# A change to a kernel

A Trainium2 kernel in Tile for eight cores. Each change is traced through the code before it is run; then its result is given, and at the end why.

## The inputs

From the reference program:

~~~python
D_MODEL = 1024
BATCH = 1
SEQ = 512
DEPTH = 1
DEC_BATCH = 1
DEC_SEQ = 1024
PAST_LEN = 128
GRID_W = 64
NA_HEADS = 8
NA_HEAD_DIM = D_MODEL // 16
NA_WIDTH = NA_HEADS * NA_HEAD_DIM
NA_KH_MAX = 8
NA_KW = 16
GLA_HEADS = 4
GLA_KEY_WIDTH = D_MODEL // 4
GLA_VAL_WIDTH = D_MODEL // 2
GLA_DK = GLA_KEY_WIDTH // GLA_HEADS
GLA_DV = GLA_VAL_WIDTH // GLA_HEADS
GLA_GATE_RANK = 16
GLA_GATE_NORMALIZER = 16.0
GLA_CHUNK = 16
D_FF = 4 * D_MODEL
RMS_EPS = 1e-6
IN_WIDTHS = (NA_WIDTH, NA_WIDTH, NA_WIDTH, GLA_KEY_WIDTH, GLA_KEY_WIDTH, GLA_VAL_WIDTH, GLA_VAL_WIDTH, GLA_GATE_RANK, GLA_GATE_RANK, D_MODEL, D_MODEL)
D_IN = sum(IN_WIDTHS)
kernel_name = 'hybrid_na_gla_encoder'
_first_inputs = setup_float32
_narrow_inputs = setup_float32
~~~

The reference program's inputs, by name, type and shape, before any split over the cores:

~~~text
x_prompt: bfloat16 [1, 512, 1024]
x_sample: bfloat16 [1, 1024, 1024]
norm_mix_g: bfloat16 [1, 1024]
w_in: bfloat16 [1, 1024, 5152]
b_in: bfloat16 [1, 5152]
na_rpb: bfloat16 [1, 8, 15, 31]
gk_fwd_w: bfloat16 [1, 16, 256]
gk_fwd_b: bfloat16 [1, 256]
gk_bwd_w: bfloat16 [1, 16, 256]
gk_bwd_b: bfloat16 [1, 256]
gla_norm_g: bfloat16 [1, 128]
w_br_na: bfloat16 [1, 512, 1024]
w_br_gla: bfloat16 [1, 512, 1024]
w_out: bfloat16 [1, 1024, 1024]
norm_mlp_g: bfloat16 [1, 1024]
w_up: bfloat16 [1, 1024, 4096]
w_down: bfloat16 [1, 4096, 1024]
norm_final_g: bfloat16 [1024]
~~~

## The kernel

This version passes the check below.

~~~python
import concourse.bass as bass
import concourse.tile as tile
from concourse import mybir
from concourse.masks import make_identity
BF = mybir.dt.bfloat16
F32 = mybir.dt.float32
ACT = mybir.ActivationFunctionType
OP = mybir.AluOpType
AX = mybir.AxisListType
EPS = 1e-6
NEG = -1.0e30
ALL = ("core_a", "core_b", "hbm")
def input_shard_spec():
    return {
        "x_prompt": (None, ALL, None),
        "x_sample": (None, ALL, None),
        "na_rpb": (None, ALL, None, None),
        "gk_fwd_w": (None, None, ("core_a", "core_b")),
        "gk_bwd_w": (None, None, ("core_a", "core_b")),
        "gk_fwd_b": (None, ("core_a", "core_b")),
        "gk_bwd_b": (None, ("core_a", "core_b")),
    }
class InOrder:
    def __init__(self, tc, eng):
        self.tc, self.eng = tc, eng
    def __getattr__(self, name):
        call = getattr(self.eng, name)
        def run(*a, **k):
            return self.tc.keep_in_program_order(call(*a, **k))
        return run
def kernel(tc, ins, outs):
    nc = tc.nc
    PE, DV, SC, GP, SY = nc.tensor, nc.vector, nc.scalar, nc.gpsimd, nc.sync
    groups = [list(range(8))]
    cst = tc.tile_pool(name="cst", bufs=1)
    wp = tc.tile_pool(name="wp", bufs=4)
    sb_cm = tc.tile_pool(name="sb", bufs=1)
    rot_cm = tc.tile_pool(name="rot", bufs=2)
    psp = tc.tile_pool(name="psp", bufs=1, space=bass.MemoryType.PSUM)
    dr = tc.tile_pool(name="dr", bufs=1, space=bass.MemoryType.DRAM)
    with cst as cst, wp as wp, psp as psp, dr as dr:
        sb = sb_cm.__enter__()
        rot = rot_cm.__enter__()
        def mmps():
            return psp.tile([128, 512], F32, name="mm", bufs=2)
        def tpps():
            return psp.tile([128, 1024], BF, name="tp", bufs=2)
        def atps():
            return psp.tile([128, 512], F32, name="at", bufs=4)
        V = rot.tile([128, 128], BF, name="P", tag="P", bufs=3)
        xs = rot.tile([128, 1024], BF, name="ee", bufs=5)
        xp = rot.tile([64, 1024], BF, name="ee", bufs=5)
        b = ins["b_in"]
        gw = cst.tile([32, 128], BF, name="gw")
        def rows(t):
            return t.rearrange("o (n w) -> (o n) w", w=128)
        V2 = rot.tile([128, 128], BF, name="P", tag="P", bufs=3)
        idn = cst.tile([128, 128], BF, name="idn")
        SC.preload_act_table_set("softplus")
        SY.dma_start(out=xs[:], in_=ins["x_sample"][0])
        SY.dma_start(out=xp[:], in_=ins["x_prompt"][0])
        GP.dma_start(out=V[0:8, :], in_=rows(ins["norm_mix_g"][0:1, :]))
        GP.dma_start(out=V[8:32, :], in_=rows(b[0:1, 0:3072]))
        make_identity(nc, idn[:])
        DV.memset(V2[32:64, :], 0.0)
        DV.memset(gw[:], 0.0)
        mhalf = cst.tile([128, 1], F32, name="mhalf")
        GP.memset(mhalf[:], -0.5)
        hist = []
        def wdma(out, in_):
            d = SY.dma_start(out=out, in_=in_)
            if len(hist) >= 3:
                tc.add_manual_dep(d.ins, hist[-3].ins.name, mybir.DependencyInfo(mybir.DependencyClass.Sync, mybir.DependencyReason.DATA), reason="pace")
            hist.append(d)
            if len(hist) >= 15:
                for _ in range(min(3, len(brs))):
                    rk, p, off, dr_ = brs.pop(0)
                    SY.dma_start(out=bia[rk][p * 16:(p + 1) * 16, :, off:off + 256],
                                 in_=bass.AP(t1.tensor, t1.offset + dr_ * 32, [[rl, 16], [480, 3], [1, 256]]))
        w_in = ins["w_in"][0]
        def load8(u, src, c0):
            for h_ in range(2):
                wdma(u[:, 4 * h_:4 * h_ + 4, :], src[512 * h_:512 * h_ + 512, c0:c0 + 512].rearrange("(k p) c -> p k c", p=128))
        def as4(u):
            return u.rearrange("p k c -> p (k c)").rearrange("p (k c) -> p k c", k=4)
        def load4(u, src):
            for h_ in range(2):
                wdma(as4(u)[:, 2 * h_:2 * h_ + 2, :], src[256 * h_:256 * h_ + 256, :].rearrange("(k p) c -> p k c", p=128))
        def wunit():
            return wp.tile([128, 2, 8, 512], BF, name="w")
        rl = 1440
        T1 = dr.tile([16, rl], BF, name="T1")
        ngt = rot.tile([16, rl], BF, name="fd", bufs=4)
        DV.memset(ngt[:], NEG)
        t1 = T1[:]
        rps = ins["na_rpb"][0, 0]
        def t1_put(c0, n, bk, off, cstep, idx, sstep):
            SY.dma_start(out=bass.AP(t1.tensor, t1.offset + c0 * rl + bk * 480 + off, [[32, 15], [rl + cstep, n], [1, 16]]),
                         in_=bass.AP(rps.tensor, rps.offset + idx, [[31, 15], [sstep, n], [1, 16]]))
        bia = [cst.tile([128, 3, 256 if i == 0 else 384], BF, name=f"bia{i}") for i in range(3)]
        DV.memset(bia[1][:], NEG)
        DV.memset(bia[2][:], NEG)
        ua, ub, uc = wunit(), wunit(), wunit()
        ulr = cst.tile([128, 8, 32], BF, name="ulr")
        SY.dma_start(out=ulr[:], in_=w_in[:, 3072:3104].rearrange("(k p) c -> p k c", p=128))
        load8(ua[:, 0], w_in, 1536)
        SY.dma_start(out=T1[:], in_=ngt[:])
        SY.dma_start(out=gw[0:16, 0:64], in_=ins["gk_fwd_w"][0])
        SY.dma_start(out=gw[16:32, 64:128], in_=ins["gk_bwd_w"][0])
        load8(ua[:, 1], w_in, 2048)
        t1_put(0, 8, 0, 0, 0, 15, -1)
        load8(ub[:, 0], w_in, 1024)
        t1_put(8, 8, 0, 0, 1, 7, 0)
        load8(ub[:, 1], w_in, 0)
        t1_put(0, 16, 1, 0, 1, 7, 0)
        load8(uc[:, 0], w_in, 512)
        t1_put(0, 8, 2, 8, 1, 7, 0)
        load8(uc[:, 1], w_in, 2560)
        t1_put(8, 8, 2, 16, 0, 7, -1)
        ug = []
        brs = []
        for r in range(8):
            brs.append((0, r, 0, 7 - r))
        for r in range(16):
            dr_, rs_ = (7 - r, 0) if r < 5 else ((3, r - 4) if r < 13 else (15 - r, 8))
            brs.append((1 + r // 8, r % 8, (rs_ - 4 * (r // 8)) * 32, dr_))
        for i in range(2):
            u = wunit()
            for j in range(2):
                load8(u[:, j], w_in, 3104 + 512 * i + 1024 * j)
            ug.append(u)
        ubr = wunit()
        for i, n in enumerate(("w_br_na", "w_br_gla")):
            load4(ubr[:, i], ins[n][0])
        uo = wunit()
        for i in range(2):
            load8(uo[:, i], ins["w_out"][0], 512 * i)
        uup = []
        for i in range(2):
            u = wunit()
            for j in range(2):
                load8(u[:, j], ins["w_up"][0], 1024 * i + 512 * j)
            uup.append(u)
        ones = cst.tile([128, 128], BF, name="ones")
        GP.memset(ones[:], 1.0)
        epsc = cst.tile([128, 1], F32, name="epsc")
        GP.memset(epsc[:], EPS)
        P1z = sb.tile([128, 12, 128], BF, name="P1z")
        P2z = sb.tile([128, 12, 128], BF, name="P2z")
        D1z = sb.tile([128, 12, 2, 128], BF, name="D1z")
        D2z = sb.tile([128, 12, 2, 128], BF, name="D2z")
        St = sb.tile([128, 12, 64], F32, name="St")
        Sfz = sb.tile([128, 12, 64], BF, name="Sfz")
        Sbz = sb.tile([128, 12, 64], BF, name="Sbz")
        DV.memset(P1z[:, :, 0:64], 0.0)
        DV.memset(P2z[:, :, 64:128], 0.0)
        DV.memset(Sfz[64:128], 0.0)
        def norm_tok(x, n):
            junk = rot.tile([128, 1024], BF, name="fd", bufs=4)
            ss = rot.tile([128, 1], F32, name="ss")
            SC.activation(out=junk[:n], in_=x[:], func=ACT.Square, accum_out=ss[:n])
            ms = rot.tile([128, 1], F32, name="ms")
            DV.tensor_scalar(out=ms[:n], in0=ss[:n], scalar1=1.0 / 1024, scalar2=EPS, op0=OP.mult, op1=OP.add)
            rs = rot.tile([128, 1], F32, name="rs")
            GP.tensor_tensor(out=rs[:n], in0=ms[:n], in1=mhalf[:n], op=OP.pow)
            un = rot.tile([128, 1024], BF, name="ee", bufs=5)
            DV.tensor_scalar(out=un[:n], in0=x[:], scalar1=rs[:n], scalar2=None, op0=OP.mult)
            return un
        uns = norm_tok(xs, 128)
        unp = norm_tok(xp, 64)
        GP.dma_start(out=V2[32:33, 0:32], in_=b[0:1, 3072:3104])
        GP.dma_start(out=V2[33:34, 0:64], in_=ins["gk_fwd_b"][0:1, :])
        GP.dma_start(out=V2[33:34, 64:128], in_=ins["gk_bwd_b"][0:1, :])
        GP.dma_start(out=V2[34:35, :], in_=ins["gla_norm_g"][0:1, :])
        GP.dma_start(out=V2[0:16, :], in_=rows(b[0:1, 3104:5152]))
        GP.dma_start(out=V2[16:24, :], in_=rows(ins["norm_mlp_g"][0:1, :]))
        GP.dma_start(out=V2[24:32, :], in_=ins["norm_final_g"].rearrange("(n w) -> n w", w=128))
        rmask = cst.tile([128, 4, 128], BF, name="rmask")
        DV.memset(rmask[:], 1.0)
        DV.memset(rmask[:, :, 0:1], 0.0)
        vps = tpps()
        PE.transpose(vps[:, 0:32], V[0:32, :], idn[0:32, 0:32])
        col = cst.tile([128, 96], F32, name="col")
        DV.tensor_copy(out=col[:, 0:32], in_=vps[:, 0:32])
        hb = cst.tile([128, 16], F32, name="hb")
        gn05 = cst.tile([128, 1], F32, name="gn05")
        ngkb = cst.tile([128, 1], F32, name="ngkb")
        uT = cst.tile([128, 8, 192], BF, name="uT")
        xT = cst.tile([128, 8, 192], BF, name="xT")
        def tok_to_feat(ts, tp_, evac):
            pvs = [tpps()[:].rearrange("p (k t) -> p k t", k=4) for _ in range(2)]
            for k in range(8):
                PE.transpose(pvs[k // 4][:, k % 4, 64:192], ts[:, k * 128:(k + 1) * 128], idn[:])
            for k in range(8):
                PE.transpose(pvs[k // 4][:, k % 4, 0:64], tp_[:64, k * 128:(k + 1) * 128], idn[:64, :64])
            for hf in range(2):
                evac(hf, pvs[hf])
        def ev_u(hf, pv):
            for k in range(4):
                kk = hf * 4 + k
                if k % 2 == 0:
                    DV.tensor_scalar(out=uT[:, kk, :], in0=pv[:, k, 0:192], scalar1=col[:, kk:kk + 1], scalar2=None, op0=OP.mult)
                else:
                    SC.activation(out=uT[:, kk, :], in_=pv[:, k, 0:192], func=ACT.Copy, scale=col[:, kk:kk + 1])
        def ev_x(hf, pv):
            SC.copy(out=xT[:, hf * 4:hf * 4 + 4, :], in_=pv[:, :, 0:192])
        tok_to_feat(uns, unp, ev_u)
        tok_to_feat(xs, xp, ev_x)
        vps = tpps()
        PE.transpose(vps[:, 0:64], V2[0:64, :], idn[0:64, 0:64])
        DV.tensor_copy(out=col[:, 32:96], in_=vps[:, 0:64])
        DV.tensor_scalar(out=hb[:], in0=col[:, 32:48], scalar1=0.5, scalar2=None, op0=OP.mult)
        DV.tensor_scalar(out=gn05[:], in0=col[:, 66:67], scalar1=0.5, scalar2=None, op0=OP.mult)
        DV.tensor_scalar(out=ngkb[:], in0=col[:, 65:66], scalar1=-1.0, scalar2=None, op0=OP.mult)
        alt = [0]
        def pjps():
            alt[0] += 1
            return (mmps if alt[0] % 2 else atps)()
        def proj(ps, lhs):
            for k in range(8):
                PE.matmul(ps, lhsT=lhs(k), rhs=uT[:, k, :], start=k == 0, stop=k == 7)
        sA = sb.tile([128, 8, 2, 192], BF, name="sA", tag="a6")
        sQ = sb.tile([128, 8, 192], BF, name="sQ", tag="sq")
        sL = sb.tile([32, 192], BF, name="sL")
        RA = sb.tile([128, 2, 1536], BF, name="RA")
        RQ = sb.tile([128, 1536], BF, name="RQ")
        RL = sb.tile([32, 1536], BF, name="RL", tag="rl")
        SEGS = ((0, 64, 0, 512), (64, 192, 512, 1536))
        pz = pjps()
        proj(pz[0:32, 0:192], lambda k: ulr[:, k, :])
        DV.tensor_scalar(out=sL[:], in0=pz[0:32, 0:192], scalar1=col[0:32, 64:65], scalar2=None, op0=OP.add)
        with tc.collective(replica_groups=groups, shared_outs=[RL[:]], sems=1) as cc:
            (r0,) = cc.sems
            n_ = 0
            for a0, a1, b0, b1 in SEGS:
                n_ += cc.remote_dma_broadcast_einops(RL[:, b0:b1].rearrange("p (r t) -> p r t", r=8), sL[:, a0:a1], remote_sem=r0, repeat="R p t -> S p R t")
            cc.wait_inc(r0, n_, acquire=[RL[:]])
        GP.memset(St[:], 0.0)
        GP.memset(Sbz[0:64], 0.0)
        for t in (D1z, D2z):
            GP.memset(t[:, :, 0, 64:128], 0.0)
            GP.memset(t[:, :, 1, 0:64], 0.0)
        def half_evac(eng, out, pz, a, bcol, scale):
            ap = pz[a * 64:a * 64 + 64, 0:192]
            bc_ = col[a * 64:a * 64 + 64, bcol:bcol + 1]
            if len(out.shape) == 3:
                ap = ap.unsqueeze(1).to_broadcast([64, out.shape[1], 192])
            if eng is SC and scale == 1.0:
                SC.activation(out=out, in_=ap, func=ACT.Identity, bias=bc_)
            else:
                eng.tensor_scalar(out=out, in0=ap, scalar1=bc_, scalar2=scale, op0=OP.add, op1=OP.mult)
        for j in range(4):
            pz = pjps()
            proj(pz[:, 0:192], lambda k: ua[:, 0, k, j * 128:(j + 1) * 128])
            for a in range(2):
                g = 2 * (j % 2) + a
                pr = slice(0, 64) if j < 2 else slice(64, 128)
                half_evac(DV if j < 2 else SC, sA[pr, 2 * g:2 * g + 2, 0, :], pz, a, 20 + j, 0.125 if j < 2 else 1.0)
        def proj_v(u, i):
            for j in range(4):
                pz = pjps()
                proj(pz[:, 0:192], lambda k: u[:, k, j * 128:(j + 1) * 128])
                for a in range(2):
                    half_evac((DV, SC)[a], sA[i * 64:i * 64 + 64, 2 * j + a, 1, :], pz, a, (16, 24)[i] + j, 1.0)
        proj_v(ua[:, 1], 1)
        def ftile():
            return rot.tile([128, 1536], F32, name="fd", bufs=4)
        def etile():
            return rot.tile([128, 1536], BF, name="ee", bufs=5)
        def v12(t):
            return t[:].rearrange("p (n t) -> p n t", t=128)
        def v24(t):
            return t[:].rearrange("p (n t) -> p n t", t=64)
        def bc(t, n):
            return t[:].unsqueeze(2).to_broadcast([128, t.shape[1], n])
        sp_ = ftile()
        for j in range(3):
            pz = atps()
            sl = slice(j * 512, (j + 1) * 512)
            PE.matmul(pz[:, :], lhsT=gw[:], rhs=RL[:, sl], start=True, stop=True)
            SC.activation(out=sp_[:, sl], in_=pz[:], func=ACT.Softplus, scale=-1.0, bias=ngkb[:])
        tc.keep_in_program_order(SC.preload_act_table_set("exp_and_others"))
        proj_v(ub[:, 0], 0)
        with tc.collective(replica_groups=groups, shared_outs=[RA[:]], sems=1) as cc:
            (r0,) = cc.sems
            n_ = 0
            for a0, a1, b0, b1 in SEGS:
                n_ += cc.remote_dma_broadcast_einops(RA[:, :, b0:b1].rearrange("p a (r t) -> p a r t", r=8), sA[:, :, :, a0:a1], remote_sem=r0, rearrange="R p S a t -> S p a R t")
            cc.wait_inc(r0, n_, acquire=[RA[:]])
        X = ftile()
        for j in range(3):
            sl = slice(j * 512, (j + 1) * 512)
            DV.tensor_tensor_scan(out=X[:, sl], data0=rmask[:].rearrange("p n t -> p (n t)"), data1=sp_[:, sl], initial=0.0, op0=OP.mult, op1=OP.add)
        bT = sb.tile([128, 12], F32, name="bT")
        bM = sb.tile([128, 12], F32, name="bM")
        bD = sb.tile([128, 24], F32, name="bD")
        dc = sb.tile([128, 12], F32, name="dc")
        GP.tensor_copy(out=bT[:], in_=v12(X)[:, :, 127])
        GP.tensor_copy(out=bM[:], in_=v12(X)[:, :, 63])
        GP.tensor_copy(out=bD[:], in_=v24(X)[:, :, 31])
        DV.tensor_tensor(out=X[64:128, :], in0=X[64:128, :], in1=sp_[64:128, :], op=OP.subtract)
        f2 = ftile()
        DV.tensor_tensor(out=v12(f2), in0=v12(X), in1=bc(bT, 128), op=OP.subtract)
        f = ftile()
        GP.tensor_tensor(out=v24(f), in0=v24(X), in1=bc(bD, 64), op=OP.subtract)
        for i in range(2):
            for j in range(4):
                pz = pjps()
                u = (ub[:, 1], uc[:, 0])[i]
                proj(pz[:, 0:192], lambda k: u[:, k, j * 128:(j + 1) * 128])
                for a in range(2):
                    half_evac((DV, SC)[i], sQ[i * 64:i * 64 + 64, 2 * j + a, :], pz, a, 8 + 4 * i + j, (0.125, 1.0)[i])
        with tc.collective(replica_groups=groups, shared_outs=[RQ[:]], sems=1) as cc:
            (r0,) = cc.sems
            n_ = 0
            for a0, a1, b0, b1 in SEGS:
                n_ += cc.remote_dma_broadcast_einops(RQ[:, b0:b1].rearrange("p (r t) -> p r t", r=8), sQ[:, :, a0:a1], remote_sem=r0, rearrange="R p S t -> S p R t")
            cc.wait_inc(r0, n_, acquire=[RQ[:]])
        trif = cst.tile([128, 128], BF, name="trif")
        trib = cst.tile([128, 128], BF, name="trib")
        GP.affine_select(out=trif[:], in_=ones[:], pattern=[[1, 128]], compare_op=OP.is_ge, fill=0.0, base=0, channel_multiplier=-1)
        GP.affine_select(out=trib[:], in_=ones[:], pattern=[[-1, 128]], compare_op=OP.is_ge, fill=0.0, base=0, channel_multiplier=1)
        PE, DV, SC = InOrder(tc, PE), InOrder(tc, DV), InOrder(tc, SC)
        sil = cst.tile([128, 4, 192], BF, name="sil")
        tg = cst.tile([128, 8, 2, 192], BF, name="tg")
        held = []
        def silu(g, gg, tt):
            DV.scalar_tensor_tensor(out=sil[:, g, :], in0=tt[:], scalar=1.0, in1=gg[:], op0=OP.add, op1=OP.mult)
        fc = [0]
        def gates():
            for g in range(4):
                fc[0] += 1
                pz = pjps() if fc[0] <= 12 else mmps()
                proj(pz[:, 0:192], lambda k: uc[:, 1, k, g * 128:(g + 1) * 128])
                gg = rot.tile([128, 192], F32, name="gg")
                DV.tensor_scalar(out=gg[:], in0=pz[:, 0:192], scalar1=col[:, 28 + g:29 + g], scalar2=None, op0=OP.add)
                tt = rot.tile([128, 192], BF, name="tt")
                SC.activation(out=tt[:], in_=gg[:], func=ACT.Tanh, scale=0.5)
                held.append((g, gg, tt))
                if len(held) > 1:
                    silu(*held.pop(0))
                yield
            silu(*held.pop(0))
            for i in range(2):
                for j in range(2):
                    for f in range(4):
                        fc[0] += 1
                        pz = pjps() if fc[0] <= 12 else mmps()
                        proj(pz[:, 0:192], lambda k: ug[i][:, j, k, f * 128:(f + 1) * 128])
                        ff = i * 4 + f
                        SC.activation(out=tg[:, ff, j, :], in_=pz[:, 0:192], func=ACT.Tanh, scale=0.5, bias=hb[:, j * 8 + ff:j * 8 + ff + 1])
                        yield
        QK1, vv = RA[:, 0], RA[:, 1]
        QK2 = sb.tile([128, 1536], BF, name="QK2", tag="q2")
        sB = sb.tile([64, 8, 192], BF, name="sB")
        RB = sb.tile([64, 8, 192], BF, name="RB")
        nao = cst.tile([128, 4, 192], BF, name="nao")
        glo = cst.tile([128, 4, 192], BF, name="glo")
        P1 = sb.tile([128, 1536], BF, name="P1", tag="rl")
        P2 = sb.tile([128, 1536], BF, name="P2")
        vT = sb.tile([128, 12, 64], BF, name="vT")
        kT = sb.tile([128, 12, 128], BF, name="kT")
        keep = {}
        def gla():
            fm = ftile()
            GP.tensor_tensor(out=v12(fm)[:, :, 0:64], in0=v12(X)[:, :, 0:64], in1=bc(bM, 64), op=OP.subtract)
            e1, e2, ed1, ed2, em = [etile() for _ in range(5)]
            q1v = QK1.rearrange("p (n t) -> p n t", t=128)
            def tr(src, dst, c0):
                for h0 in (0, 8):
                    n = min(8, 12 - h0)
                    ps = tpps()
                    pv = ps[:].rearrange("p (n t) -> p n t", t=128)
                    for j in range(n):
                        PE.transpose(pv[:, j, :], src[:, (h0 + j) * 128:(h0 + j + 1) * 128], idn[:])
                    SC.copy(out=dst[:, h0:h0 + n, :], in_=pv[:, 0:n, c0:c0 + 64])
            def dz(e, dst, src):
                for hf in range(2):
                    sl = slice(hf * 64, hf * 64 + 64)
                    DV.tensor_tensor(out=dst[:, :, hf, sl], in0=src[:, :, sl], in1=v12(e)[:, :, sl], op=OP.mult)
            def states(lo, L):
                ps = atps()
                pv = ps[:].rearrange("p (n t) -> p n t", t=64)
                for i in range(L - 1):
                    nf, nb_ = lo + i, lo + L - 1 - i
                    PE.matmul(pv[0:64, i, :], lhsT=kT[:, nf, 0:64], rhs=vT[:, nf, :], start=True, stop=True)
                    PE.matmul(pv[64:128, i, :], lhsT=kT[:, nb_, 64:128], rhs=vT[:, nb_, :], start=True, stop=True)
                DV.tensor_copy(out=St[:, lo + 1, :], in_=pv[:, 0, :])
                for i in range(1, L - 1):
                    DV.scalar_tensor_tensor(out=St[:, lo + i + 1, :], in0=St[:, lo + i, :], scalar=dc[:, lo + i:lo + i + 1], in1=pv[:, i, :], op0=OP.mult, op1=OP.add)
            SC.activation(out=e1[:], in_=X[:], func=ACT.Exp, scale=-1.0 / 16)
            DV.tensor_tensor(out=v12(fm)[:, :, 64:128], in0=bc(bM, 64), in1=v12(X)[:, :, 64:128], op=OP.subtract)
            SC.activation(out=e2[:], in_=f2[:], func=ACT.Exp, scale=1.0 / 16)
            yield
            DV.tensor_scalar(out=f[:], in0=f[:], scalar1=640.0, scalar2=-640.0, op0=OP.min, op1=OP.max)
            DV.tensor_copy(out=dc[0:64, :], in_=bT[0:64, :])
            for lo, L in ((0, 4), (4, 8)):
                DV.tensor_copy(out=dc[64:128, lo:lo + L], in_=bT[64:128, lo:lo + L][:, ::-1])
            DV.tensor_copy(out=QK2[0:64, :], in_=QK1[64:128, :])
            DV.tensor_copy(out=QK2[64:128, :], in_=QK1[0:64, :])
            SC.activation(out=ed1[:], in_=f[:], func=ACT.Exp, scale=-1.0 / 16)
            yield
            DV.tensor_tensor(out=P1[:], in0=QK1, in1=e1[:], op=OP.mult)
            SC.activation(out=ed2[:], in_=f[:], func=ACT.Exp, scale=1.0 / 16)
            tr(vv, vT[:], 64)
            yield
            DV.tensor_tensor(out=P2[:], in0=QK2[:], in1=e2[:], op=OP.mult)
            tr(P1[:], kT[:, :, 64:128], 64)
            yield
            dz(ed1, D1z, q1v)
            SC.activation(out=em[:], in_=fm[:], func=ACT.Exp, scale=1.0 / 16)
            SC.activation(out=dc[:], in_=dc[:], func=ACT.Exp, scale=-1.0 / 16)
            tr(P2[:], kT[:, :, 0:64], 0)
            yield
            dz(ed2, D2z, v12(QK2))
            yield
            states(0, 4)
            DV.tensor_tensor(out=P1z[:, :, 64:128], in0=q1v[:, :, 64:128], in1=v12(em)[:, :, 64:128], op=OP.mult)
            DV.tensor_tensor(out=P2z[:, :, 0:64], in0=v12(QK2)[:, :, 0:64], in1=v12(em)[:, :, 0:64], op=OP.mult)
            yield
            states(4, 8)
            yield
            def scores(g):
                pf, pb = atps(), atps()
                for j in range(4):
                    n = g * 4 + j
                    fv, bv = pf[:, j * 128:(j + 1) * 128], pb[:, j * 128:(j + 1) * 128]
                    for hf in range(2):
                        sl = slice(hf * 64, hf * 64 + 64)
                        PE.matmul(fv[:, sl], lhsT=D2z[0:64, n, hf, :], rhs=D1z[0:64, n, hf, sl], start=True, stop=hf == 0)
                        if hf == 1:
                            PE.matmul(fv[:, sl], lhsT=P2z[0:64, n, :], rhs=P1z[0:64, n, sl], start=False, stop=True)
                    for hf in range(2):
                        sl = slice(hf * 64, hf * 64 + 64)
                        PE.matmul(bv[:, sl], lhsT=D1z[64:128, n, hf, :], rhs=D2z[64:128, n, hf, sl], start=True, stop=hf == 1)
                        if hf == 0:
                            PE.matmul(bv[:, sl], lhsT=P1z[64:128, n, :], rhs=P2z[64:128, n, sl], start=False, stop=True)
                af = rot.tile([128, 4, 128], BF, name="af")
                ab = rot.tile([128, 4, 128], BF, name="ab")
                DV.tensor_tensor(out=af[:], in0=pf[:].rearrange("p (n t) -> p n t", t=128), in1=trif[:].unsqueeze(1).to_broadcast([128, 4, 128]), op=OP.mult)
                DV.tensor_tensor(out=ab[:], in0=pb[:].rearrange("p (n t) -> p n t", t=128), in1=trib[:].unsqueeze(1).to_broadcast([128, 4, 128]), op=OP.mult)
                return af, ab
            def outp(g, af, ab, sG):
                po = mmps()
                lo, L = (0, 4) if g == 0 else (4, 8)
                for j in range(4):
                    n = g * 4 + j
                    i = n - lo
                    ov = po[0:64, j * 128:(j + 1) * 128]
                    cs = slice(n * 128, (n + 1) * 128)
                    todo = [(vT[:, n, :], af[:, j, :]), (vT[:, n, :], ab[:, j, :])]
                    if i > 0:
                        todo.append((Sfz[:, n, :], P1[:, cs]))
                    if i < L - 1:
                        todo.append((Sbz[:, lo + L - 1 - i, :], P2[:, cs]))
                    for m, (l_, r_) in enumerate(todo):
                        PE.matmul(ov, lhsT=l_, rhs=r_, start=m == 0, stop=m == len(todo) - 1)
                if g == 0:
                    SC.copy(out=sG[:, :, 0:64], in_=po[0:64, :].rearrange("p (r t) -> p r t", r=8))
                else:
                    SC.copy(out=sG[:, (g - 1) * 4:g * 4, 64:192], in_=po[0:64, :].rearrange("p (r t) -> p r t", r=4))
            sG = sb.tile([64, 8, 192], BF, name="sG", tag="a6")
            sqg = keep["sqg"] = rot.tile([128, 4, 192], BF, name="ee", bufs=5)
            RG = sb.tile([64, 8, 192], BF, name="RG", tag="q2")
            a0 = scores(0)
            yield
            SC.copy(out=Sfz[0:64, :, :], in_=St[0:64, :, :])
            SC.copy(out=Sbz[64:128, :, :], in_=St[64:128, :, :])
            a1 = scores(1)
            yield
            outp(0, *a0, sG)
            a2 = scores(2)
            yield
            outp(1, *a1, sG)
            yield
            outp(2, *a2, sG)
            with tc.collective(replica_groups=groups, shared_outs=[RG[:]], sems=1) as cc:
                (r0,) = cc.sems
                n1 = cc.remote_dma_broadcast_einops(RG[:], sG[:], remote_sem=r0, rearrange="R p S f -> S p R f")
                cc.wait_inc(r0, n1, acquire=[RG[:]])
            yield
            RGv = RG[:].rearrange("p (j two) t -> p j two t", two=2)
            for hf in range(2):
                DV.tensor_copy(out=glo[hf * 64:hf * 64 + 64], in_=RGv[:, :, hf, :])
            DV.tensor_tensor(out=sqg[:], in0=glo[:], in1=glo[:], op=OP.mult)
            yield
        def gla_norm():
            sqg = keep["sqg"]
            ps = atps()
            for h in range(4):
                PE.matmul(ps[:, h:h + 1], lhsT=sqg[:, h, 64:192], rhs=ones[:, 0:1], start=True, stop=True)
            for h in range(4):
                PE.matmul(ps[0:64, 4 + h:5 + h], lhsT=sqg[:, h, 0:64], rhs=ones[:, 0:1], start=True, stop=True)
            mg_ = rot.tile([128, 8], F32, name="mg_", bufs=1)
            DV.memset(mg_[64:128, 4:8], 1.0)
            DV.tensor_scalar(out=mg_[:, 0:4], in0=ps[:, 0:4], scalar1=1.0 / 128, scalar2=EPS, op0=OP.mult, op1=OP.add)
            DV.tensor_scalar(out=mg_[0:64, 4:8], in0=ps[0:64, 4:8], scalar1=1.0 / 128, scalar2=EPS, op0=OP.mult, op1=OP.add)
            rg = rot.tile([128, 8], BF, name="rg", bufs=1)
            GP.tensor_tensor(out=rg[:], in0=mg_[:], in1=mhalf[:].to_broadcast([128, 8]), op=OP.pow)
            DV.tensor_tensor(out=glo[:], in0=glo[:], in1=sil[:], op=OP.mult)
            yield
            for hf in range(2):
                ps = atps()
                pv = ps[:, 0:384].rearrange("p (a t) -> p a t", a=2)
                for a in range(2):
                    h = 2 * hf + a
                    PE.matmul(pv[:, a, 64:192], lhsT=rg[:, h:h + 1].to_broadcast([128, 128]), rhs=idn[:], start=True, stop=True)
                for a in range(2):
                    h = 2 * hf + a
                    PE.matmul(pv[:, a, 0:64], lhsT=rg[0:64, 4 + h:5 + h].to_broadcast([64, 128]), rhs=idn[0:64, 0:64], start=True, stop=True)
                gv = glo[:, 2 * hf:2 * hf + 2, :]
                DV.scalar_tensor_tensor(out=gv, in0=gv, scalar=gn05[:], in1=pv, op0=OP.mult, op1=OP.mult)
            yield
        nqB = sb.tile([128, 12, 128], BF, name="nqB")
        GP.memset(nqB[0:64], 0.0)
        vW = sb.tile([128, 4, 24 * 32], BF, name="vW", tag="a6")
        W0 = (0, 8, 24, 32)
        vn = sb.tile([128, 25 * 64], BF, name="vn")
        GP.memset(vn[:, 24 * 64:], 0.0)
        nkp = RQ[:, 0:512].rearrange("p (r c) -> p r c", c=64)
        nks = RQ[:, 512:1536].rearrange("p (r c) -> p r c", c=64)
        def na():
            vvr = vv.rearrange("p (r c) -> p r c", c=64)
            for w in range(4):
                GP.tensor_copy(out=vW[:, w].rearrange("p (r c) -> p r c", c=32), in_=vvr[:, :, W0[w]:W0[w] + 32])
            for i in range(3):
                DV.tensor_copy(out=nqB[64:128, 4 * i:4 * i + 4, :].rearrange("p w (r c) -> p r w c", c=16),
                               in_=RQ[0:64, 512 * i:512 * i + 512].rearrange("p (r w c) -> p r w c", w=4, c=16))
            yield
            for w in range(4):
                ps = tpps()
                pv = ps[:, 0:768].rearrange("p (n t) -> p n t", t=128)
                for gi in range(6):
                    PE.transpose(pv[:, gi, :], vW[:, w, gi * 128:(gi + 1) * 128], idn[:])
                DV.tensor_copy(out=vn[:, w * 384:w * 384 + 384].rearrange("p (n t) -> p n t", t=64), in_=pv[:, :, 0:64])
                yield
            def s1(bk_):
                rk, w = bk_ // 4, bk_ % 4
                bk = (0, 1, 1, 2)[w]
                ng = 2 if rk == 0 else 3
                nkey = ng * 128
                ks = slice(W0[w], W0[w] + 32)
                kvw = nkp[:, :, ks] if rk == 0 else nks[:, (rk - 1) * 4:(rk - 1) * 4 + 12, ks]
                sp = atps()
                PE.matmul(sp[:, 0:nkey], lhsT=nqB[:, rk * 4 + w, :], rhs=kvw, start=True, stop=False)
                PE.matmul(sp[:, 0:nkey], lhsT=idn[:], rhs=bia[rk][:, bk, :], start=False, stop=True)
                mx = rot.tile([128, 1], F32, name="mx", bufs=4)
                DV.tensor_reduce(out=mx[:], in_=sp[:, 0:nkey], axis=AX.X, op=OP.max, negate=True)
                P = rot.tile([128, 384], BF, name="P", bufs=3)
                sm = rot.tile([128, 1], F32, name="sm", bufs=4)
                SC.activation(out=P[:, 0:nkey], in_=sp[:, 0:nkey], func=ACT.Exp, bias=mx[:], accum_out=sm[:])
                return P, sm
            def s2(bk_, P, sm):
                nkey = 256 if bk_ < 4 else 384
                rc = rot.tile([128, 1], F32, name="rc", bufs=4)
                DV.reciprocal(out=rc[:], in_=sm[:])
                DV.tensor_scalar(out=P[:, 0:nkey], in0=P[:, 0:nkey], scalar1=rc[:], scalar2=None, op0=OP.mult)
            def s3(bk_, P):
                ng = 2 if bk_ < 4 else 3
                pt = tpps()
                for j in range(ng):
                    PE.transpose(pt[:, j * 128:(j + 1) * 128], P[:, j * 128:(j + 1) * 128], idn[:])
                PT = rot.tile([128, 384], BF, name="PT", bufs=2)
                DV.tensor_copy(out=PT[:, 0:ng * 128], in_=pt[:, 0:ng * 128])
                return PT
            def s4(bk_, PT):
                rk, w = bk_ // 4, bk_ % 4
                ng = 2 if rk == 0 else 3
                g0 = (0, 2, 3)[rk]
                po = mmps()
                for j in range(ng):
                    PE.matmul(po[:, 0:128], lhsT=vn[:, (w * 6 + g0 + j) * 64:(w * 6 + g0 + j) * 64 + 128], rhs=PT[:, j * 128:(j + 1) * 128], start=j == 0, stop=j == ng - 1)
                if rk == 0:
                    SC.copy(out=sB[0:64, :, 16 * w:16 * w + 16], in_=po[0:64, 0:128].rearrange("p (r c) -> p r c", c=16))
                else:
                    s0 = (rk - 1) * 4
                    for par in range(2):
                        a = 64 + par * 64 + 16 * w
                        SC.copy(out=sB[0:64, s0:s0 + 4, a:a + 16],
                                in_=po[0:64, 0:128].rearrange("p (s two c) -> p s two c", two=2, c=16)[:, :, par, :])
            st = {}
            for t in range(15):
                if t < 12:
                    st[t] = s1(t)
                if 2 <= t < 14:
                    st[t - 2] = s3(t - 2, st[t - 2][0])
                if 1 <= t < 13:
                    s2(t - 1, *st[t - 1])
                if t >= 3:
                    s4(t - 3, st[t - 3])
                yield
        streams = {"g": gla(), "n": na(), "f": gates(), "r": gla_norm()}
        def play(order):
            for c in order:
                next(streams[c], 0)
        play("gf" "gff" "gff" "gff" "gff" "ngf" "nf" "gf" "nng" "nf" "gng" "nf" "gngn" "nf" "gngn" "nnf" "nnnnnn")
        with tc.collective(replica_groups=groups, shared_outs=[RB[:]], sems=1) as cc:
            (r0,) = cc.sems
            n1 = cc.remote_dma_broadcast_einops(RB[:], sB[:], remote_sem=r0, rearrange="R p S f -> S p R f")
            cc.wait_inc(r0, n1, acquire=[RB[:]])
        play("rfrf" "r")
        for c in "gnfr":
            for _ in streams[c]:
                pass
        PE, DV, SC = nc.tensor, nc.vector, nc.scalar
        RBv = RB[:].rearrange("p (j two) t -> p j two t", two=2)
        for hf in range(2):
            DV.tensor_copy(out=nao[hf * 64:hf * 64 + 64], in_=RBv[:, :, hf, :])
        rot_cm.__exit__(None, None, None)
        sb_cm.__exit__(None, None, None)
        sb_cm = tc.tile_pool(name="sb2", bufs=1, reuse_waits="tile")
        rot_cm = tc.tile_pool(name="rot2", bufs=2, reuse_waits="tile")
        sb = sb_cm.__enter__()
        rot = rot_cm.__enter__()
        cnt = [0]
        def wnext():
            cnt[0] += 1
            if cnt[0] <= 4:
                return sb.tile([128, 2, 8, 512], BF, name=f"w2_{cnt[0]}")
            return wunit()
        for i in range(2, 4):
            u = wnext()
            for j in range(2):
                load8(u[:, j], ins["w_up"][0], 1024 * i + 512 * j)
            uup.append(u)
        udn = []
        for i in range(4):
            u = wnext()
            for j in range(2):
                load4(u[:, j], ins["w_down"][0, (2 * i + j) * 512:(2 * i + j + 1) * 512, :])
            udn.append(u)
        mg = sb.tile([128, 8, 192], BF, name="mg")
        ubv = [ubr[:, i].rearrange("p k c -> p (k c)").rearrange("p (k c) -> p k c", k=4) for i in range(2)]
        for f_ in range(8):
            ps = pjps()
            for i, src in enumerate((nao, glo)):
                for k in range(4):
                    PE.matmul(ps[:, i * 192:(i + 1) * 192], lhsT=ubv[i][:, k, f_ * 128:(f_ + 1) * 128], rhs=src[:, k, :], start=k == 0, stop=k == 3)
            mt = rot.tile([128, 2, 192], BF, name="mt")
            DV.scalar_tensor_tensor(out=mt[:], in0=tg[:, f_], scalar=1.0, in1=ps[:, 0:384].rearrange("p (a t) -> p a t", a=2), op0=OP.add, op1=OP.mult)
            DV.tensor_tensor(out=mg[:, f_, :], in0=mt[:, 0, :], in1=mt[:, 1, :], op=OP.add)
        h1 = sb.tile([128, 8, 192], F32, name="h1")
        u2 = sb.tile([128, 8, 192], BF, name="u2")
        psn = psp.tile([128, 512], F32, name="tp", bufs=2)
        for f_ in range(8):
            ps = pjps()
            for k in range(8):
                PE.matmul(ps[:, 0:192], lhsT=uo[:, f_ // 4, k, (f_ % 4) * 128:(f_ % 4 + 1) * 128], rhs=mg[:, k, :], start=k == 0, stop=k == 7)
            DV.scalar_tensor_tensor(out=h1[:, f_, :], in0=ps[:, 0:192], scalar=0.5, in1=xT[:, f_, :], op0=OP.mult, op1=OP.add)
            sq = rot.tile([128, 192], BF, name="sq")
            SC.activation(out=sq[:], in_=h1[:, f_, :], func=ACT.Square)
            DV.tensor_scalar(out=u2[:, f_, :], in0=h1[:, f_, :], scalar1=col[:, 48 + f_:49 + f_], scalar2=None, op0=OP.mult)
            PE.matmul(psn[:, 0:192], lhsT=ones[:], rhs=sq[:], start=f_ == 0, stop=f_ == 7)
        rn2 = sb.tile([128, 192], F32, name="rn2")
        DV.tensor_scalar(out=rn2[:], in0=psn[:, 0:192], scalar1=1.0 / 1024, scalar2=EPS, op0=OP.mult, op1=OP.add)
        DV.reciprocal(out=rn2[:], in_=rn2[:])
        hd = sb.tile([128, 32, 192], BF, name="hd")
        for f_ in range(32):
            ps = pjps()
            u = uup[f_ // 8]
            for k in range(8):
                PE.matmul(ps[:, 0:192], lhsT=u[:, (f_ // 4) % 2, k, (f_ % 4) * 128:(f_ % 4 + 1) * 128], rhs=u2[:, k, :], start=k == 0, stop=k == 7)
            rl_ = rot.tile([128, 192], BF, name="rl_")
            SC.activation(out=rl_[:], in_=ps[:, 0:192], func=ACT.Relu)
            DV.tensor_tensor(out=hd[:, f_, :], in0=rl_[:], in1=rl_[:], op=OP.mult)
        pts, ptp = tpps(), tpps()
        pss, psq = atps(), atps()
        udv = [[u[:, j].rearrange("p k c -> p (k c)").rearrange("p (k c) -> p k c", k=4) for j in range(2)] for u in udn]
        for f_ in range(8):
            ps = pjps()
            for k in range(32):
                PE.matmul(ps[:, 0:192], lhsT=udv[k // 8][(k // 4) % 2][:, k % 4, f_ * 128:(f_ + 1) * 128], rhs=hd[:, k, :], start=k == 0, stop=k == 31)
            h2 = rot.tile([128, 192], F32, name="h2")
            DV.tensor_tensor(out=h2[:], in0=ps[:, 0:192], in1=rn2[:], op=OP.mult)
            GP.tensor_tensor(out=h2[:], in0=h2[:], in1=h1[:, f_, :], op=OP.add)
            sq = rot.tile([128, 192], BF, name="sq")
            SC.activation(out=sq[:], in_=h2[:], func=ACT.Square)
            hg = rot.tile([128, 192], BF, name="hg")
            DV.tensor_scalar(out=hg[:], in0=h2[:], scalar1=col[:, 56 + f_:57 + f_], scalar2=None, op0=OP.mult)
            PE.matmul(pss[:, 0:1], lhsT=sq[:, 64:192], rhs=ones[:, 0:1], start=f_ == 0, stop=f_ == 7)
            PE.matmul(psq[0:64, 0:1], lhsT=sq[:, 0:64], rhs=ones[:, 0:1], start=f_ == 0, stop=f_ == 7)
            PE.transpose(pts[:, f_ * 128:(f_ + 1) * 128], hg[:, 64:192], idn[:])
            PE.transpose(ptp[0:64, f_ * 128:(f_ + 1) * 128], hg[:, 0:64], idn[:])
        Os = sb.tile([128, 1024], BF, name="Os")
        Op = sb.tile([64, 1024], BF, name="Op")
        rf = sb.tile([128, 2], F32, name="rf")
        rf2 = sb.tile([128, 2], F32, name="rf2")
        for n, j, pt, O, pq in ((128, 0, pts, Os, pss), (64, 1, ptp, Op, psq)):
            DV.tensor_scalar(out=rf[:n, j:j + 1], in0=pq[:n, 0:1], scalar1=1.0 / 1024, scalar2=EPS, op0=OP.mult, op1=OP.add)
            GP.tensor_tensor(out=rf2[:n, j:j + 1], in0=rf[:n, j:j + 1], in1=mhalf[:n], op=OP.pow)
            DV.tensor_scalar(out=O[:, 0:512], in0=pt[:n, 0:512], scalar1=rf2[:n, j:j + 1], scalar2=None, op0=OP.mult)
            SC.activation(out=O[:, 512:1024], in_=pt[:n, 512:1024], func=ACT.Copy, scale=rf2[:n, j:j + 1])
        Es = wp.tile([128, 8, 1024], BF, name="w")
        Ep = wp.tile([64, 8, 1024], BF, name="w")
        with tc.collective(replica_groups=groups, shared_outs=[Es[:], Ep[:]], sems=2) as cc:
            ra, rb = cc.sems
            n1 = cc.remote_dma_broadcast_einops(Es[:], Os[:], remote_sem=ra, repeat="R p f -> S p R f")
            n2 = cc.remote_dma_broadcast_einops(Ep[:], Op[:], remote_sem=rb, repeat="R p f -> S p R f")
            cc.wait_inc(ra, n1, acquire=[Es[:]])
            cc.wait_inc(rb, n2, acquire=[Ep[:]])
        for r in range(8):
            SY.dma_start(out=outs[1][0, r * 128:(r + 1) * 128, :], in_=Es[:, r, :])
        SY.dma_start(out=outs[0][0].rearrange("(r t) d -> t r d", t=64), in_=Ep[:])
        rot_cm.__exit__(None, None, None)
        sb_cm.__exit__(None, None, None)
~~~

## The check

Each version is built for the chip and then run in the instruction-level simulator with its race detector on. The run must end, and the outputs must be finite and agree with the reference within bounds. A version can fail by a data race, a semaphore race, a deadlock, NaN or inf, wrong values, a read of memory that it has not written, or a refusal by the build. The simulator fills memory that was never written with NaN and refuses most reads of bytes that still belong to an earlier tile. Tile gives a tile its slot at its first write; tiles of one tag take their slots in the order in which the code first writes them, while other ready work may be reordered; a deadlock over slots is found when the kernel is built.

## Change 1, to the kernel above

~~~diff
--- before.py
+++ after.py
@@ -340,7 +340,8 @@
                 if len(held) > 1:
                     silu(*held.pop(0))
                 yield
-            silu(*held.pop(0))
+            while held:
+                silu(*held.pop(0))
             for i in range(2):
                 for j in range(2):
                     for f in range(4):
@@ -362,8 +363,10 @@
         kT = sb.tile([128, 12, 128], BF, name="kT")
         keep = {}
         def gla():
+            GP.tensor_scalar(out=f[:], in0=f[:], scalar1=640.0, scalar2=-640.0, op0=OP.min, op1=OP.max)
             fm = ftile()
             GP.tensor_tensor(out=v12(fm)[:, :, 0:64], in0=v12(X)[:, :, 0:64], in1=bc(bM, 64), op=OP.subtract)
+            GP.tensor_tensor(out=v12(fm)[:, :, 64:128], in0=bc(bM, 64), in1=v12(X)[:, :, 64:128], op=OP.subtract)
             e1, e2, ed1, ed2, em = [etile() for _ in range(5)]
             q1v = QK1.rearrange("p (n t) -> p n t", t=128)
             def tr(src, dst, c0):
@@ -389,35 +392,32 @@
                 for i in range(1, L - 1):
                     DV.scalar_tensor_tensor(out=St[:, lo + i + 1, :], in0=St[:, lo + i, :], scalar=dc[:, lo + i:lo + i + 1], in1=pv[:, i, :], op0=OP.mult, op1=OP.add)
             SC.activation(out=e1[:], in_=X[:], func=ACT.Exp, scale=-1.0 / 16)
-            DV.tensor_tensor(out=v12(fm)[:, :, 64:128], in0=bc(bM, 64), in1=v12(X)[:, :, 64:128], op=OP.subtract)
             SC.activation(out=e2[:], in_=f2[:], func=ACT.Exp, scale=1.0 / 16)
             yield
-            DV.tensor_scalar(out=f[:], in0=f[:], scalar1=640.0, scalar2=-640.0, op0=OP.min, op1=OP.max)
+            DV.tensor_tensor(out=P1[:], in0=QK1, in1=e1[:], op=OP.mult)
+            tr(vv, vT[:], 64)
+            yield
+            tr(P1[:], kT[:, :, 64:128], 64)
+            SC.activation(out=ed1[:], in_=f[:], func=ACT.Exp, scale=-1.0 / 16)
+            DV.tensor_copy(out=QK2[0:64, :], in_=QK1[64:128, :])
+            DV.tensor_copy(out=QK2[64:128, :], in_=QK1[0:64, :])
+            DV.tensor_tensor(out=P2[:], in0=QK2[:], in1=e2[:], op=OP.mult)
             DV.tensor_copy(out=dc[0:64, :], in_=bT[0:64, :])
             for lo, L in ((0, 4), (4, 8)):
                 DV.tensor_copy(out=dc[64:128, lo:lo + L], in_=bT[64:128, lo:lo + L][:, ::-1])
-            DV.tensor_copy(out=QK2[0:64, :], in_=QK1[64:128, :])
-            DV.tensor_copy(out=QK2[64:128, :], in_=QK1[0:64, :])
-            SC.activation(out=ed1[:], in_=f[:], func=ACT.Exp, scale=-1.0 / 16)
-            yield
-            DV.tensor_tensor(out=P1[:], in0=QK1, in1=e1[:], op=OP.mult)
+            yield
+            tr(P2[:], kT[:, :, 0:64], 0)
+            SC.activation(out=dc[:], in_=dc[:], func=ACT.Exp, scale=-1.0 / 16)
             SC.activation(out=ed2[:], in_=f[:], func=ACT.Exp, scale=1.0 / 16)
-            tr(vv, vT[:], 64)
-            yield
-            DV.tensor_tensor(out=P2[:], in0=QK2[:], in1=e2[:], op=OP.mult)
-            tr(P1[:], kT[:, :, 64:128], 64)
-            yield
             dz(ed1, D1z, q1v)
+            yield
             SC.activation(out=em[:], in_=fm[:], func=ACT.Exp, scale=1.0 / 16)
-            SC.activation(out=dc[:], in_=dc[:], func=ACT.Exp, scale=-1.0 / 16)
-            tr(P2[:], kT[:, :, 0:64], 0)
-            yield
             dz(ed2, D2z, v12(QK2))
             yield
             states(0, 4)
+            yield
             DV.tensor_tensor(out=P1z[:, :, 64:128], in0=q1v[:, :, 64:128], in1=v12(em)[:, :, 64:128], op=OP.mult)
             DV.tensor_tensor(out=P2z[:, :, 0:64], in0=v12(QK2)[:, :, 0:64], in1=v12(em)[:, :, 0:64], op=OP.mult)
-            yield
             states(4, 8)
             yield
             def scores(g):
@@ -593,7 +593,7 @@
         def play(order):
             for c in order:
                 next(streams[c], 0)
-        play("gf" "gff" "gff" "gff" "gff" "ngf" "nf" "gf" "nng" "nf" "gng" "nf" "gngn" "nf" "gngn" "nnf" "nnnnnn")
+        play("gf" "gf" "gf" "gf" "gf" "nf" "gnnf" "gnnf" "gnf" "gnf" "gnf" "gnf" "gnf" "nf" "nf" "nnf" "nnn" "nngn")
         with tc.collective(replica_groups=groups, shared_outs=[RB[:]], sems=1) as cc:
             (r0,) = cc.sems
             n1 = cc.remote_dma_broadcast_einops(RB[:], sB[:], remote_sem=r0, rearrange="R p S f -> S p R f")
~~~

### Trace

1. Hunks in diff order.
- `gates`: the single `silu(*held.pop(0))` becomes a `while held` loop; touches `sil` and tags `gg`, `tt`.
- `gla` head: the clamp of `f` and the second half of `fm` move to GP (tag `fd`).
- `gla` body: `P1`, `tr`, `QK2`, `P2`, `dc`, `ed1`, `ed2`, `em`, `dz` are reordered; one yield moves from after `P2z` to after `states(0, 4)`. Tags `ee`, `rl`, `q2`, PSUM `tp`, `at`.
- `play` string: a new interleave of g, n, f. It affects tags `a6`, `at`, `mm`, `tp` and the place of the RG collective.

2. `held`: trip g=0 leaves one entry; g=1 appends a second and pops one; g=3 also leaves one. The `while` therefore runs once, on the fifth f call. `gg(2)` takes the slot of `gg(0)`, whose silu was emitted in trip 1. Identical behaviour.

3. GP operands. `GP.tensor_scalar(out=f[:]...)` works on SBUF F32; `fm` reads `bM` and `X`, also SBUF. No PSUM operand, which the Trainium skill's GPSIMD page forbids. Does the clamp read a written `f`? `GP.tensor_tensor(out=v24(f)...)` filled all 1536 columns earlier, and both are tracked tile accesses, so Tile orders them. `f` inside `gla` is the outer tile: the `for f in range(4)` is local to `gates`. Both `fm` halves, 0:64 and 64:128, are written before `em` reads it.

4. Tag `fd`, 4 slots: `ngt`, two `junk`, `sp_`, then `X`, `f2`, `f`, `fm`. `fm` needs the slot of `sp_`, last read by the DV subtract into `X[64:128]`, emitted long before. Values: min 640 then max -640, as before, so the exponent is at most 40 and finite.

5. Tag `ee`, 5 slots: `xs, xp, uns, unp`, then first writes `e1, e2` (segment 1), `ed1` (3), `ed2` (4), `em` (5). That is the creation order. `sqg` follows, taking the slot of `e1`, whose last read is the `P1` multiply in segment 2. No cycle.

6. Data order in `gla`. `P1` (2) needs `e1` (1). `tr(P1)` (3) follows it. `QK2` is copied before `P2` in segment 3. `dc` rows 0:64 and 64:128 (columns 0:4, 4:12) are filled in 3 and exponentiated in 4. `tr(P2)` in 4 completes `kT`. `states(0, 4)` in 6 reads `kT`, `vT`, `dc`: all produced. `P1z` and `P2z` in 7 precede `scores(0)` in 8. `P1` reuses the `rl` slot of `RL`, last read by the gate matmuls before the streams.

7. Counts. `gla` has 13 yields; the string holds 5+2+5+1 = 13 g. `na` has 1+4+15 = 20; the string holds 1+4+5+2+2+3+3 = 20 n. f appears 16 times out of 20; `rfrf` gives two and the drain two. Is `sB` whole before the RB broadcast? The last n is step 20, t=14, giving `s4(11)`: yes. Is `sqg` written before `gla_norm`? g13 is in `nngn`, before the first r: yes.

8. Tag `a6`, one slot: `sA`, `vW`, `sG`. Could `sG` be first written while PE, held in program order, has `vW` transposes still to come? `vW` is written at n1 and last read at n5. Sequence: n1; g6 n2 n3; g7 n4 n5; g8 n6; g9 n7; g10. `outp(0)` writes `sG` in g10, after n5. Closed. `q2`: `QK2` is last read by `P2z` in g7; `RG` is received in g12.

9. PSUM. With PE, DV and SC in program order, a slot wait on a later evacuation would lock. `states`, `scores`, `s1` and the gates evacuate `at` or `mm` within their own step; `tr` and `s3` do so for `tp`; `outp` and `s4` for `mm`. No bank is held across a yield. Each state matmul has its own start and stop, and its columns are read as plain data; the Trainium skill's PSUM page says `first_mm` clears bits, not data.

10. `P` with 3 slots: step t writes P(t), taking P(t-3), last read by `s3(t-3)` at step t-1. The order inside `na` is untouched. The `w` tag: `uup[1]` waits for `ug[1]` readers, the last f calls; those come after RB and depend on no `uup` data.

11. Weighing: the riskiest new access is the first write of `sG` in the slot of `vW`, closed by n5 preceding g10; the next is the GP clamp of `f`, closed by its earlier full write. No fault is found; the forecast is a pass.

Verdict before the run: it passes the check (chance of passing: 90 in 100).

### Result

The version passed the check.

## Why change 1 passed

A near version deadlocked:

~~~text
concourse.bass_interp.DeadlockException: Deadlock detected!
Tile gg_711 (needed by I-712, InstTensorScalarPtr from kernel.py::29) is waiting for a slot of tag 'gg' (without tag= or offset=, a tile's tag is its name) of pool 'rot' (bufs=2); all of that tag's slots are held by gg_645, gg_675.
Tile RG_870 (needed by I-1108, InstRemoteDMABroadcastHostgenTriggerAnt from kernel.py::477) is waiting for a slot of tag 'q2' of pool 'sb' (bufs=1); all of that tag's slots are held by QK2_611.
[cut]
~~~

From that version to this one:

~~~diff
--- before.py
+++ after.py
@@ -338,5 +338,5 @@
                 SC.activation(out=tt[:], in_=gg[:], func=ACT.Tanh, scale=0.5)
                 held.append((g, gg, tt))
-                if len(held) > 2:
+                if len(held) > 1:
                     silu(*held.pop(0))
                 yield
~~~

The place where it could most easily have broken is the two-slot tag `gg`, because the rewritten `gates` drain and the new `play` string touch its neighbourhood. `rot` has bufs=2, so two `gg` tiles can be live. Each is released only after its `silu`, whose `DV.scalar_tensor_tensor` reads `gg[:]`.

The line that keeps it right is `if len(held) > 1:`. On the second f call the silu of tile 0 is issued before the third call's `DV.tensor_scalar(out=gg[:]...)` asks for a slot, so the third tile finds one that will be freed by earlier work.

The near version has `> 2` there. Its third call writes a third `gg` while `held` still holds two, and silu 0 comes only after that write. `DV` is wrapped in `InOrder`, so silu 0 cannot be moved ahead of the write that waits for it. The message says this: `gg_711` waits while `gg_645` and `gg_675` hold all slots. `RG_870`, waiting behind `QK2_611`, is likely a consequence: the `P2z` multiply that last reads `QK2` stands later on the same ordered DV queue.

The rule comes from the code and the message: a slot's release must not stand behind the write that needs the slot in a kept order.

On a chip. No chip run of this version is shown, and a pass in the simulator leaves that open.

The trace in hindsight. The forecast was right. Step 2 decided it: one entry stays in `held` after each call, so two `gg` slots suffice; it names the slot reuse but does not say that DV's kept order makes it essential. Step 9 states the in-order danger, but for PSUM only.

The counts of step 7 hold. The new string has 5+1+2+5+2+1 = 16 f; `gates` yields 4+16 = 20 times, and `rfrf` gives two, leaving two to the drain.

Step 10 is inexact in saying that the readers of `ug[1]` come after RB: f calls 13 to 20 read it, and calls 13 to 16 stand in the string before RB, so only the last four come after. None of the eight reads `uup` data, so its conclusion stands. The pass settles the open doubts about `sG` after `vW` and the moved GP clamp.

To carry over. When a deferred consumer holds rotating tiles on an engine kept in program order, count the tiles live when the next one is first written, and check that a release is issued before that write.
